# A change to a kernel

A Trainium2 kernel in Tile. Each change is traced through the code before it is run; then its result is given, and at the end why.

## The inputs

From the reference program:

~~~python
D_MODEL = 1024
BATCH = 1
SEQ = 256
DEPTH = 2
BLOCK = 128
A_HEADS = 8
A_HEAD_DIM = 64
A_WIDTH = A_HEADS * A_HEAD_DIM
DILATED = ((128, 1), (512, 4), (2048, 16))
B_WIDTH = D_MODEL - A_WIDTH
SCONV_WIDTH = 3
IN_SPLITS = (A_WIDTH, A_WIDTH, A_WIDTH, B_WIDTH, B_WIDTH, B_WIDTH)
IN_WIDTH = sum(IN_SPLITS)
RET_HEADS = 4
RET_KDIM = D_MODEL // RET_HEADS
RET_VDIM = 2 * D_MODEL // RET_HEADS
RET_CHUNK = 128
ROPE_BASE = 10000.0
D_FF = 2816
FFN_CONV_WIDTH = 3
EPS = 1e-6
N_EVEN = (DEPTH + 1) // 2
N_ODD = DEPTH // 2
CHUNK = 64
N_A = DEPTH // 2
N_B = DEPTH - N_A
POOL_WINDOWS = (2, 4, 8, 16)
N_POOL = len(POOL_WINDOWS)
POOL_GD = D_MODEL // N_POOL
N_HEADS = 8
QK_NOPE = 128
QK_ROPE = 64
V_DIM = 128
Q_RANK = 384
KV_RANK = 256
ROPE_THETA = 10000.0
ATTN_SCALE = 1.0 / math.sqrt(QK_NOPE + QK_ROPE)
Q_BLOCK = 128
N_GROUPS = 4
EXPERTS_PER_GROUP = 8
N_EXPERTS = N_GROUPS * EXPERTS_PER_GROUP
TOP_K = 2
D_EXPERT = 512
ROW_BLOCK = 256
_drawn_inputs = setup_inputs
def setup_inputs(seed=0):
    out = dict(first_inputs(seed))
    for name, value in second_inputs(seed + 1).items():
        if name != "x":
            out[name + "_2"] = value
    return out
def setup_inputs(seed=0):
    import zlib
    import numpy as np
    out = dict(_drawn_inputs(seed))
    spreads = {}
    factors = {'even_q_gain': 4.707,
     'even_k_gain': 4.775,
     'pool_norm_2': 3.025,
     'pool_b_2': 3.457,
     'pool_scale_2': 2.744,
     'kv_in_norm_2': 8.0,
     'kv_norm_2': 8.0,
     'attn_norm_2': 8.0,
     'q_norm_2': 8.0,
     'router_group_b_2': 21.436,
     'router_expert_b_2': 3.86,
     'final_norm_2': 8.104}
    for name, (base, spread) in spreads.items():
        noise = np.random.default_rng([zlib.crc32(name.encode()), seed]).standard_normal(out[name].shape)
        drawn = base * np.exp(spread * noise) if base else spread * noise
        out[name] = __import__('jax').numpy.asarray(drawn.astype(out[name].dtype))
    for name, factor in factors.items():
        out[name] = (out[name] * factor).astype(out[name].dtype)
    return out
~~~

## The kernel

This version passes the check below. Parts that the changes do not touch are left out, as marked.

~~~python
import math
from contextlib import ExitStack
import numpy as np
import concourse.bass as bass
import concourse.tile as tile
from concourse import mybir
from concourse._compat import with_exitstack
F32 = mybir.dt.float32
F32R = mybir.dt.float32r
I32 = mybir.dt.int32
BF16 = mybir.dt.bfloat16
AF = mybir.ActivationFunctionType
OP = mybir.AluOpType
AX = mybir.AxisListType
PSUM = bass.MemoryType.PSUM
P = 128
S = 256
NT = S // P
D = 1024
KT = D // P
EPS = 1e-6
N_FB = 22
# ... lines 23 to 26 left out
RSQRT_MAGIC = float(0x5F3759DF)
RING = 12
RING_ELEMS = 2048
GRAN = 512
NW = 5
# ... lines 32 to 34 left out
for _name, _w in (("even_norm", 8), ("q_gain", 1), ("k_gain", 1), ("sconv", 12), ("odd_norm", 8),
# ... lines 36 to 43 left out
for _name, _w in (("tri", 128), ("slot", 128), ("lnc", 384),
                  ("mask", 384), ("cos", 64), ("sin", 64), ("ebase", 32), ("pbase", 16),
                  ("i4", 4), ("i8", 8)):
    CONSTS[_name] = (_n, _w)
    _n += _w
NCONST = _n
POOL_WINDOWS = (2, 4, 8, 16)
PW = 144
class Ring:
    def __init__(self, nc, pool, chunks):
# ... lines 54 to 60 stand in the diff
            w = src.shape[-1]
            self.nc.sync.dma_start(t[:, :w], src)
            self.tiles[self.n] = t
            self.n += 1
    def get(self, c, oldest):
        self.load_to(oldest + RING)
        return self.tiles[c]
class Split:
    def __init__(self, nc, ring, pool, granules):
        self.nc, self.ring, self.pool, self.gr = nc, ring, pool, granules
# ... lines 71 to 76 left out
        self.oldest.append(granules[-1][0] + 1)
    def hi(self):
        chunk, off, size, gain = self.gr[self.n_hi]
        raw = self.ring.get(chunk, self.oldest[self.n_lo])[:, off:off + size]
        hi = self.pool.tile([P, GRAN], F32R, name="whi", tag="whi", bufs=NW)
        lo = self.pool.tile([P, GRAN], F32R, name="wlo", tag="wlo", bufs=NW)
        if gain is None:
            self.nc.scalar.copy(hi[:, :size], raw)
        else:
            self.nc.scalar.activation(hi[:, :size], raw, AF.Copy, scale=gain)
        self.out[self.n_hi] = (hi, lo, raw)
        self.n_hi += 1
    def lo(self):
        gain, size = self.gr[self.n_lo][3], self.gr[self.n_lo][2]
        hi, lo, raw = self.out[self.n_lo]
        V = self.nc.vector
        if gain is None:
            V.tensor_tensor(lo[:, :size], raw, hi[:, :size].bitcast(F32), op=OP.subtract)
        else:
            V.scalar_tensor_tensor(lo[:, :size], raw, gain, hi[:, :size].bitcast(F32),
                                   op0=OP.mult, op1=OP.subtract)
        self.n_lo += 1
        self.ring.load_to(self.oldest[self.n_lo] + RING)
    def to(self, n):
        while self.n_lo < min(n, len(self.gr)):
            if self.n_hi == self.n_lo:
                self.hi()
            self.lo()
    def fill(self):
        self.to(self.done + NW)
    def step(self):
        while self.n_lo < self.n_hi:
            self.lo()
        for _ in range(2):
            if self.n_hi < min(self.done + NW, len(self.gr)):
                self.hi()
    def get(self):
# ... lines 114 to 117 left out
        self.out.pop(i - 1, None)
# ... lines 119 to 121 left out
class Net:
    def __init__(self, ctx, tc, io, out, stop=None):
        self.tc, self.nc, self.io, self.out, self.stop = tc, tc.nc, io, out, stop
        self.keep = ctx.enter_context(tc.tile_pool(name="keep", bufs=1))
# ... lines 126 to 133 left out
        self.sp = None
    def tick(self):
        self.t += 1
        for fn in self.due.pop(self.t, []):
            fn()
        if self.sp:
            self.sp.step()
    def after(self, n, fn):
        self.due.setdefault(self.t + n, []).append(fn)
    def chain(self, *fns, wait=1):
        for i, fn in enumerate(fns):
            self.after(wait + i, fn)
    def drain(self):
        while self.due:
            self.tick()
# ... lines 149 to 154 left out
    def t2(self, i, shape, dt=F32):
        return self.ph.tile(shape, dt, name=f"t2_{i}", tag=f"t2_{i}")
    def t1(self, i, shape, dt=F32):
        return self.ph.tile(shape, dt, name=f"t1_{i}", tag=f"t1_{i}")
# ... lines 159 to 165 left out
    def cst(self, name):
        o, w = CONSTS[name]
        return self.const[:, o:o + w]
    def mm3(self, out, lh, ll, rh, rl, start=False, stop=False):
        mm = self.nc.tensor.matmul
        mm(out, lh, rh, start=start, stop=False, skip_group_check=True)
        mm(out, lh, rl, start=False, stop=False, skip_group_check=True)
        mm(out, ll, rh, start=False, stop=stop, skip_group_check=True)
    def mm(self, out, l, r, start=True, stop=True):
# ... lines 175 to 191 stand in the diff
                                           op0=OP.mult, op1=OP.mult)
            else:
# ... lines 194 to 200 stand in the diff
                                  scale=1.0 / math.sqrt(D), accum_out=self.ssq[:, half, tt:tt + 1])
    def squares(self, tt):
        for half in range(2):
            self.square_sum(tt, half)
# ... lines 205 to 216 stand in the diff
        rb = self.small("rb", [P, S])
        st = {}
        def diag():
            for tt in range(NT):
                nc.vector.tensor_scalar(d[:, tt, :], self.ident, r[:, tt:tt + 1], None, op0=OP.mult)
        def product():
            st["ps"] = self.spare
            for tt in range(NT):
                self.mm(st["ps"][:, tt * P:(tt + 1) * P], self.ones, d[:, tt, :])
        def copy():
            nc.scalar.copy(rb, st["ps"][:, :S])
            done(rb)
        diag()
        self.chain(product, copy)
    def hi_lo(self, hi, lo, src, gain=None):
        self.to_hi(hi, src, gain)
        self.to_lo(lo, hi, src, gain)
    def to_hi(self, hi, src, gain=None):
        if gain is None:
            self.nc.scalar.copy(hi, src)
        else:
            self.nc.scalar.activation(hi, src, AF.Copy, scale=gain)
    def to_lo(self, lo, hi, src, gain=None):
        if gain is None:
            self.nc.vector.tensor_tensor(lo, src, hi.bitcast(F32), op=OP.subtract)
        else:
            self.nc.vector.scalar_tensor_tensor(lo, src, gain, hi.bitcast(F32), op0=OP.mult, op1=OP.subtract)
# ... lines 244 to 246 left out
    def split_bank(self, hl, ps, b, gain, lo):
        hi, lw = hl
        for k in range(2):
# ... lines 250 to 252 left out
            if lo:
                self.to_lo(lw[:, kt, :], hi[:, kt, :], src, g)
            else:
                self.to_hi(hi[:, kt, :], src, g)
# ... lines 257 to 263 left out
    def close(self, acc, blocks, block, turn, later=True, squares=False):
        self.drain()
# ... lines 266 to 268 left out
        for tt in range(NT):
            self.residual(tt, 0, acc[tt][0])
            if squares:
# ... lines 272 to 276 left out
        for tt in range(NT):
            self.residual(tt, 1, acc[tt][1])
            if squares:
                self.square_sum(tt, 1)
        rest()
        if later:
            self.drain()
# ... lines 284 to 286 left out
    def split_turn(self, gain):
        hl = self.parts()
        banks = [self.pb() for _ in range(4)]
        self.spare = banks[3]
        def turn(half):
            self.turn_half(banks, half)
            a, b = 2 * half, 2 * half + 1
            for i in (a, b):
                self.split_bank(hl, banks[i], i, gain, False)
            self.split_bank(hl, banks[a], a, gain, True)
# ... lines 297 to 305 stand in the diff
        def add(arr, i, granules, glist):
            c = len(chunks)
            chunks.append(arr[i])
            for off, size, gain in granules:
                glist.append((c, off, size, gain))
        four = [(i * GRAN, GRAN, None) for i in range(4)]
        by_half = [four[i] for i in (0, 2, 1, 3)]
        for i in range(6):
            add(io["w_qkv"], i, four, g1)
# ... lines 315 to 325 left out
        self.pool_chunk = len(chunks)
        add(io["pool_w"], 0, four, g1)
        self.moe_first = [len(chunks)]
        for e in range(N_E // 2):
            self.moe_chunks(chunks, 0, e)
# ... lines 331 to 340 left out
        self.moe_first.append(len(chunks))
        for e in range(N_E // 2):
            self.moe_chunks(chunks, 1, e)
        self.ring = Ring(self.nc, self.ringp, chunks)
        self.sp1 = Split(self.nc, self.ring, self.wp, g1)
        self.sp2 = Split(self.nc, self.ring, self.wp, g2)
    def ffn_chunks(self, add, glist, l):
# ... lines 348 to 350 left out
        def down(j):
            if not dn:
                add(io["f_dn"], l * (N_FB // 2) + j // 2,
                    [four[i] for i in (0, 2, 1, 3)] if j == N_FB - 2 and l == 0 else four, dn)
            glist.append(dn.pop(0))
            glist.append(dn.pop(0))
        for j in range(N_FB):
            add(io["f_up"], l * N_FB + j, four, glist)
            if j >= LAG:
                down(j - LAG)
        for j in range(N_FB - LAG, N_FB):
            down(j)
    def moe_chunks(self, chunks, l, pair):
        io = self.io
        for w, k in (("e_gate", 8), ("e_up", 8), ("e_down", 4)):
            for i in range(2):
                for e in (2 * pair, 2 * pair + 1):
                    src = io[w][l, e].rearrange("(p k) f -> p (k f)", k=k)
                    chunks.append(src[:, i * 2048:(i + 1) * 2048])
    def start(self):
# ... lines 371 to 376 left out
        self.ssq = self.keep.tile([P, 2, NT], F32, name="ssq")
        for tt in range(NT):
            nc.sync.dma_start(self.x[:, tt, :], io["x"][0, tt * P:(tt + 1) * P, :])
        nc.sync.dma_start(self.cols, io["cols"])
        d = self.t1(0, [P, P], I32)
# ... lines 382 to 385 left out
        self.sp = self.sp1
        self.ring.load_to(2)
# ... lines 388 to 392 left out
    def router_consts(self):
        nc, io = self.nc, self.io
        self.rw, self.rbias = [], []
        for l in range(2):
# ... lines 397 to 402 left out
            self.rw.append(w)
            self.rbias.append(b)
    def by_512(self, bank, xh, xl, steps=True):
        ps = [bank() for _ in range(NT)]
        for kt in range(KT):
            wh, wl = self.sp.get()
            for tt in range(NT):
                ts = slice(tt * P, (tt + 1) * P)
                self.mm3(ps[tt], xh[:, kt, ts], xl[:, kt, ts], wh, wl, start=kt == 0, stop=kt == KT - 1)
            self.sp.used()
            self.tick()
        return ps
    def proj_half(self, acc, half, block, first, last):
        h, l, i = block
        wh, wl = self.sp.get()
        for tt in range(NT):
            ts = slice(tt * P, (tt + 1) * P)
            self.mm3(acc[tt][half], h[:, i, ts], l[:, i, ts], wh, wl, start=first, stop=last)
        self.sp.used()
    def out_proj(self, acc, blocks, first=True):
        for n, block in enumerate(blocks):
            for half in range(2):
                self.proj_half(acc, half, block, first and n == 0, False)
                self.tick()
    def out_last(self, acc, blocks, gain):
        hl, turn = self.split_turn(gain)
        self.close(acc, 2, lambda half, n: self.proj_half(acc, half, blocks[n], False, n == 1), turn)
        return hl
    def softmax(self, ps, scale, bias, s):
        V, A = self.nc.vector, self.nc.scalar
# ... lines 433 to 435 left out
        def maxima():
            V.scalar_tensor_tensor(s, ps[:, :3 * P], scale, bias, op0=OP.mult, op1=OP.add)
            for tt, (a, b) in enumerate(spans):
                V.tensor_reduce(m[:, tt:tt + 1], s[:, a:b], axis=AX.X, op=OP.max, negate=True)
        def exps():
            for tt, (a, b) in enumerate(spans):
                A.activation(s[:, a:b], s[:, a:b], AF.Exp, bias=m[:, tt:tt + 1], accum_out=den[:, tt:tt + 1])
        def scaled():
            V.reciprocal(den, den)
            for tt, (a, b) in enumerate(spans):
                V.tensor_scalar(s[:, a:b], s[:, a:b], den[:, tt:tt + 1], None, op0=OP.mult)
        return maxima, exps, scaled
    def transposed_probs(self, s, bank, t):
        st = {}
# ... lines 450 to 453 left out
        return product, lambda: self.nc.scalar.copy(t, st["ps"][:, :3 * P])
    def even(self, hl):
        nc, V, A = self.nc, self.nc.vector, self.nc.scalar
        xh, xl = hl
        sp = self.sp
        st = {}
# ... lines 460 to 472 left out
        self.chain(*self.norms(st), squared)
        qk = []
        def squares(i):
            for tt in range(NT):
                st[i, tt] = self.t2(5 + tt, [P, 512])
                A.activation(st[i, tt], qk[i][tt], AF.Square)
# ... lines 479 to 481 left out
        def factors():
# ... lines 483 to 485 left out
            V.tensor_scalar(hs, hs, EPS, None, op0=OP.add)
            f = self.rsqrt(hs.rearrange("p a b c -> p (a b c)"), 32, "h").rearrange(
# ... lines 488 to 498 left out
        def head_t(i, b):
# ... lines 500 to 504 left out
            self.after(1, lambda: A.activation(qkT[i][:, 2 * b:2 * b + 2, :], ps.rearrange("p (a t) -> p a t", a=2),
                                               AF.Copy, scale=self.col(("q_gain", "k_gain")[i])))
        qk.append(self.by_512(self.pa, xh, xl))
        self.chain(lambda: squares(0), lambda: sums(0))
        qk.append(self.by_512(self.pa, xh, xl))
        self.chain(lambda: squares(1), lambda: sums(1), factors, lambda: normed(0), lambda: normed(1),
# ... lines 511 to 513 left out
        def evac_v():
            for tt in range(NT):
                A.activation(v[:, tt, :], vps[tt], AF.Copy, scale=st["r"][:, tt:tt + 1])
# ... lines 517 to 520 left out
        def head(h):
# ... lines 522 to 526 left out
            s = self.t2(h % 3, [P, 3 * P])
            t = self.t2(3 + h % 2, [P, 3 * P])
# ... lines 529 to 537 left out
            steps = [*self.softmax(ps, 0.125, self.cst("lnc"), s), *self.transposed_probs(s, self.pa, t), values]
            if h % 2:
                steps += [lambda: self.to_hi(av["h"][:, pr, :], av[pr][:, :S]),
                          lambda: self.to_lo(av["l"][:, pr, :], av["h"][:, pr, :], av[pr][:, :S])]
            self.chain(*steps)
        def conv(i, pc, pg):
            c1, t, y = (self.t1(n, [P, S]) for n in range(3))
            z = zs[i % 2]
            def gated():
                V.tensor_tensor(t, pc[:, S:2 * S], c1, op=OP.mult)
                V.tensor_tensor(z[:, 2:], t, rb2, op=OP.mult)
            def taps():
                V.scalar_tensor_tensor(y, z[:, 1:S + 1], self.col("sconv", 4 + i), y, op0=OP.mult, op1=OP.add)
                V.scalar_tensor_tensor(y, z[:, 0:S], self.col("sconv", i), y, op0=OP.mult, op1=OP.add)
            def gate():
                V.tensor_tensor(y, y, st["rb"], op=OP.mult)
                V.tensor_tensor(y, pg[:, :S], y, op=OP.mult)
            self.chain(lambda: A.copy(c1, pc[:, 0:S]), gated,
                       lambda: A.activation(y, z[:, 2:], AF.Copy, scale=self.col("sconv", 8 + i)),
                       taps, gate, lambda: self.to_hi(bh[:, i, :], y),
                       lambda: self.to_lo(bl[:, i, :], bh[:, i, :], y))
        for h in range(8):
            self.after(4 + 3 * h, lambda h=h: head(h))
        for i in range(4):
            pc, pg = self.pb(), self.pb()
            for kt in range(KT):
                wh, wl = sp.get()
# ... lines 565 to 568 left out
                sp.used()
                self.tick()
            conv(i, pc, pg)
        acc = [[self.pa(), self.pb()] for _ in range(NT)]
        self.out_proj(acc, [(bh, bl, i) for i in range(3)])
        for i in range(3):
            self.out_proj(acc, [(av["h"], av["l"], i)], first=False)
        return self.out_last(acc, [(bh, bl, 3), (av["h"], av["l"], 3)], "ffn_norm0")
    def ffn(self, l, hl, early, late=None):
        nc, V, A = self.nc, self.nc.vector, self.nc.scalar
        xh, xl = hl
        sp = self.sp
        us = [self.w4(t, [P, 2, S + 2]) for t in "abc"]
        for u in us:
            nc.gpsimd.memset(u[:, :, 0:2], 0.0)
        early()
        acc = [[self.pa() for _ in range(2)] for _ in range(NT)]
        hid, st = {}, {}
        self.chain(*self.norms(st), lambda: self.row_bcast(st["r"], lambda rb: st.update(rb=rb)), wait=2)
        t0 = self.t
        def conv(tap, gv, j):
# ... lines 590 to 617 stand in the diff
                wh, wl = sp.get()
                for k in range(2):
                    kt = 2 * g + k
                    for gv in range(2):
                        c = slice((2 * k + gv) * P, (2 * k + gv + 1) * P)
                        self.mm3(ps[:, gv * S:(gv + 1) * S], wh[:, c], wl[:, c], xh[:, kt, :], xl[:, kt, :],
                                 start=kt == 0 and gv == 0, stop=kt == KT - 1)
                sp.used()
                self.tick()
# ... lines 627 to 640 stand in the diff
            for half in range(2):
                wh, wl = ws[half]
                self.mm3(acc[tt][half], h[:, i, ts], lo[:, i, ts], wh, wl, stop=True)
            for half in range(2):
                self.residual(tt, half, acc[tt][half])
                self.square_sum(tt, half)
        sp.used()
    def retention_consts(self):
        self.rot = self.w4("f", [P, 4, S])
        self.nc.gpsimd.dma_start(self.rot[:, 0:2, :], self.io["rot"])
# ... lines 651 to 653 left out
    def retention(self, hl):
        nc, V, A = self.nc, self.nc.vector, self.nc.scalar
        xh, xl = hl
        sp = self.sp
        acc = [[self.pa() for _ in range(2)] for _ in range(NT)]
        st = {}
# ... lines 660 to 662 left out
        self.chain(*self.norms(st), lambda: self.row_bcast(st["r"], got_rb), wait=2)
        oT = {}
        def o_t(h, o, b):
            ps = self.pb()
            for k in range(2):
                for tt in range(NT):
                    self.transpose(ps[:, k * S + tt * P:k * S + (tt + 1) * P],
                                   o[:, tt, (2 * b + k) * P:(2 * b + k + 1) * P])
            def part(lo):
                for k in range(2):
                    kb = 2 * b + k
                    src, g = ps[:, k * S:(k + 1) * S], self.col("gn", 4 * h + kb)
                    if lo:
                        self.to_lo(oT[h][1][:, kb, :], oT[h][0][:, kb, :], src, g)
                    else:
                        self.to_hi(oT[h][0][:, kb, :], src, g)
            self.chain(lambda: part(False), lambda: part(True))
        for h in range(4):
            pq, pk = self.pb(), self.pb()
            for kt in range(KT):
                wh, wl = sp.get()
# ... lines 684 to 688 left out
                sp.used()
                self.tick()
            qk = self.w4("a", [P, 2, 2, S])
            def rotated(i, ps):
                t = [self.t2(2 * i + j, [P, 2, S]) for j in range(2)]
# ... lines 694 to 701 left out
            self.chain(*rotated(0, pq), *rotated(1, pk))
            pv = self.by_512(self.pb, xh, xl)
            v = self.w4("c", [P, NT, 512])
            for tt in range(NT):
                self.after(1, lambda tt=tt, v=v, pv=pv:
                           A.activation(v[:, tt, :], pv[tt], AF.Copy, scale=st["r"][:, tt:tt + 1]))
# ... lines 708 to 712 left out
            sc = self.t2(4, [P, 3 * P])
# ... lines 714 to 719 left out
            for tt in range(NT):
                self.after(1, lambda tt=tt, sg=sg, pg=pg:
                           A.activation(sg[:, tt, :], pg[tt], AF.Silu, scale=st["r"][:, tt:tt + 1]))
            po = [self.pb() for _ in range(NT)]
            self.mm(po[0], sc[:, 0:P], v[:, 0, :])
            self.mm(po[1], sc[:, P:S], v[:, 0, :], stop=False)
            self.mm(po[1], sc[:, S:], v[:, 1, :], start=False)
            mv = self.small("gn_mv", [P, NT, 2])
            var = self.small("gn_v", [P, NT])
            o = self.w4("g", [P, NT, 512])
            def stats(po=po, mv=mv):
                for tt in range(NT):
# ... lines 732 to 752 stand in the diff
        return self.out_last(acc, [(*oT[3], i) for i in (2, 3)], "ffn_norm1")
    def pool_consts(self):
        nc, io = self.nc, self.io
        self.win = [self.w4("d", [P, 4, PW]), self.w4("e", [P, 4, P])]
        nc.gpsimd.dma_start(self.win[0], io["win"][:, :4 * PW].rearrange("p (g t) -> p g t", g=4))
        nc.gpsimd.dma_start(self.win[1], io["win"][:, 4 * PW:].rearrange("p (g t) -> p g t", g=4))
        self.ps_row = self.w4("g", [P, D])
        nc.gpsimd.dma_start(self.ps_row, io["pool_scale"].to_broadcast([P, D]))
        row, scale = self.t2(6, [2, 512]), self.w4("h", [2, 512])
        nc.gpsimd.dma_start(row, io["pool_b"][0].rearrange("(h g) c -> h (g c)", h=2))
        nc.gpsimd.dma_start(scale, io["pool_scale"][0].rearrange("(h c) -> h c", h=2))
        nc.gpsimd.tensor_tensor(row, row, scale, op=OP.mult)
        self.bias = self.w4("f", [2, 2, 512], F32R)
        self.pick = self.t1(2, [2, 2, P], F32R)
        def split():
            self.hi_lo(self.bias[:, 0, :], self.bias[:, 1, :], row)
            for half in range(2):
                nc.scalar.activation(self.pick[:, half, :], self.ones[0:2, :], AF.Copy,
                                     scale=self.ident[0:2, half:half + 1])
        self.after(20, split)
    def pool_weights(self):
        raw = self.ring.tiles[self.pool_chunk].rearrange("p (g k c) -> p g k c", g=4, k=2)
        scale = self.ps_row.rearrange("p (g c) -> p g c", g=4)
        for k in range(2):
            self.nc.gpsimd.tensor_tensor(raw[:, :, k, :], raw[:, :, k, :], scale, op=OP.mult)
    def pool(self):
        nc, V = self.nc, self.nc.vector
        win = self.win
        acc = [[self.pa() for _ in range(2)] for _ in range(NT)]
        for tt in range(NT):
            for half in range(2):
                for i in range(2):
                    self.mm(acc[tt][half], self.pick[:, half, :], self.bias[:, i, :], start=i == 0, stop=False)
        banks = [self.pb() for _ in range(4)]
        for tt in range(NT):
            V.tensor_scalar(win[tt], win[tt], self.rstd(tt), None, op0=OP.mult)
# ... lines 789 to 796 left out
        for b in range(4):
            for lo in (False, True):
                self.split_bank(hl, banks[b], b, "pool_norm", lo)
        turn = self.route_turn(0)
        for half in range(2):
            for g in range(2):
                wh, wl = self.sp.get()
                for tt in range(NT):
                    ts = slice(tt * P, (tt + 1) * P)
                    for k in range(2):
                        c = slice(k * 256, (k + 1) * 256)
                        kt = 4 * half + 2 * g + k
                        self.mm3(acc[tt][half][:, g * 256:(g + 1) * 256], hl[0][:, kt, ts], hl[1][:, kt, ts],
                                 wh[:, c], wl[:, c], stop=k == 1)
                    if g:
                        self.residual(tt, half, acc[tt][half])
# ... lines 813 to 815 left out
                self.sp.used()
                self.sp.step()
        self.sp = None
        turn(1)()
    def route_turn(self, l):
# ... lines 821 to 823 left out
        def turn(half):
# ... lines 825 to 827 left out
            for b in (2 * half, 2 * half + 1):
                dst = self.xT[half][:, 2 * (b % 2):2 * (b % 2) + 2, :]
                src = banks[b].rearrange("p (a t) -> p a t", a=2)
                self.nc.scalar.copy(dst, src)
# ... lines 832 to 836 left out
        for tt in range(NT):
# ... lines 838 to 840 left out
    def route(self, l):
        nc, V, A = self.nc, self.nc.vector, self.nc.scalar
        self.logits(1)
        ps = self.lps
        r = self.rstd()
        self.xg = self.ph.tile([P, NT, KT, P], F32, name="xg", tag="x8b")
        for tt in range(NT):
            A.activation(self.xg[:, tt], self.x[:, tt, :].rearrange("t (p k) -> t k p", k=KT), AF.Copy,
                         scale=r[:, tt:tt + 1])
        lg = self.small("lg", [P, NT, 36])
        for tt in range(NT):
# ... lines 852 to 868 left out
        def group_exp():
            V.tensor_tensor(ex, gl, gm[:, :, None].to_broadcast([P, NT, 4]), op=OP.subtract)
            A.activation(ex, ex, AF.Exp)
# ... lines 872 to 879 left out
        for c in range(2):
# ... lines 881 to 893 left out
            hots.append(hot)
            tops.append(m)
# ... lines 896 to 902 left out
        V.tensor_tensor(b3, hots[0], hots[1], op=OP.add)
        V.tensor_tensor(b3, b3, gw, op=OP.mult)
        ps, tot = self.pa(), self.pa()
# ... lines 906 to 908 left out
        for tt in range(NT):
# ... lines 910 to 920 left out
    def weights(self):
        V, A = self.nc.vector, self.nc.scalar
        ghot, ex, tops, tot = self.late
        d = tops[1]
        V.tensor_tensor(d, tops[1], tops[0], op=OP.subtract)
        V.tensor_tensor(d, d, ghot, op=OP.mult)
        e2 = self.small("e2", [P, NT])
        V.tensor_reduce(e2, d, axis=AX.X, op=OP.add)
        A.activation(e2, e2, AF.Exp)
        A.preload_act_table(AF.Silu)
        den = self.small("den", [P, NT])
        V.tensor_reduce(den, ex, axis=AX.X, op=OP.add)
        t = self.small("e2p", [P, NT])
        V.tensor_scalar(t, e2, 1.0, None, op0=OP.add)
        V.tensor_tensor(den, den, t, op=OP.mult)
# ... lines 936 to 944 left out
        over = self.small("over", [1, 1], I32)
        V.tensor_scalar(over, cmax, float(CAP), None, op0=OP.is_gt)
        return over
    def hot(self, place):
        V = self.nc.vector
        hot = self.t1(1, [P, NT, P])
        t = self.t1(0, [P, NT, P])
        slot = self.cst("slot")
        for tt in range(NT):
            V.tensor_scalar(t[:, tt, :], slot, place[:, 2 * tt:2 * tt + 1], None, op0=OP.is_equal)
        for tt in range(NT):
# ... lines 956 to 971 left out
    def shares(self, place, t=2):
        V = self.nc.vector
        b = self.t2(0, [P, 4, P])
# ... lines 975 to 978 left out
        w = self.t1(t, [P, NT, P])
        V.tensor_tensor(w, b[:, 0:4:2, :], b[:, 1:4:2, :], op=OP.add)
        return w
    def shares_t(self, w, i):
        ps = self.pb()
        for tt in range(NT):
            self.transpose(ps[:, tt * P:(tt + 1) * P], w[:, tt, :])
        wT = self.t2(4 + i % 3, [P, S])
        self.nc.scalar.copy(wT, ps[:, :S])
        return wT
    def hidden(self, pg, pu):
        s = self.t2(1, [P, 512])
        self.nc.scalar.activation(s, pg, AF.Silu)
        h = self.t2(2, [P, 4, P])
# ... lines 993 to 995 left out
    def hidden_t(self, h):
        ps = self.pb()
        for k in range(4):
            self.transpose(ps[:, k * P:(k + 1) * P], h[:, k, :])
        hT = self.t2(3, [P, 4, P])
        self.nc.scalar.copy(hT, ps.rearrange("p (k s) -> p k s", k=4))
        return hT
    def overflow(self, l, over, i):
        nc, V = self.nc, self.nc.vector
# ... lines 1005 to 1007 left out
        with self.tc.If(rv > 0):
            V.tensor_copy(place, self.place.rearrange("p t c -> p (t c)"))
            with self.tc.For_i(0, N_E, 2) as e0:
# ... lines 1011 to 1017 left out
                for rnd in range(1, S // CAP):
# ... lines 1019 to 1022 left out
                    for wn in ("e_gate", "e_up"):
# ... lines 1024 to 1030 left out
                        gu.append(ps)
# ... lines 1032 to 1049 left out
    def moe(self, l):
        nc, V, A, T = self.nc, self.nc.vector, self.nc.scalar, self.nc.tensor
# ... lines 1052 to 1054 left out
        acc = [[self.pa() for _ in range(2)] for _ in range(NT)]
        xg, wT, y = {}, {}, {}
        def part(i, tt, c):
            self.mm(acc[tt][c], wT[i][:, tt * P:(tt + 1) * P], y[i][:, c * 512:(c + 1) * 512],
# ... lines 1059 to 1063 left out
        for i in range(n_pair):
            g = xg.pop(i)
            c0 = base + 12 * i
            more = i + 1 < n_pair
# ... lines 1068 to 1070 left out
            if more and i:
                hot = self.hot(self.places[:, i + 1, :])
            for m in range(2):
                ps = self.pb()
                for b in range(2):
                    n = c0 + 4 * m + 2 * b
                    t = [self.ring.get(n + e, n) for e in range(2)]
# ... lines 1078 to 1082 left out
                gu.append(ps)
                if m == 0 and i == 0:
                    hot = self.hot(self.places[:, i + 1, :])
                    wT[i] = self.shares_t(w, i)
            if more:
                w = self.shares(self.places[:, i + 1, :])
            h = self.hidden(*gu)
            if more:
                xg[i + 1] = self.gather(l, hot, "ab"[(i + 1) % 2])
            if i:
                for tt in range(NT):
# ... lines 1094 to 1099 stand in the diff
                t = [self.ring.get(n + e, n) for e in range(2)]
                for k in range(2):
                    for c in range(2):
                        for e in range(2):
                            self.mm(py[c][64 * e:64 * e + 64, :], hT[:, 2 * b + k, 64 * e:64 * e + 64],
                                    t[e][:, k * 1024 + c * 512:k * 1024 + (c + 1) * 512],
                                    start=b + k == 0, stop=b + k == 2)
            y[i] = self.w4("cd"[i % 2], [P, D])
            A.copy(y[i][:, 0:512], py[0])
            V.tensor_copy(y[i][:, 512:], py[1])
            if i == OVER_AT:
# ... lines 1111 to 1118 stand in the diff
                    part(last, tt, half)
            self.close(acc, 1, block, turn)
            return hl
        fin = self.w4("e", [P, D])
        nc.gpsimd.dma_start(fin, self.io["final_norm"][None, :].to_broadcast([P, D]))
        for tt in range(NT):
            for c in range(2):
                part(last, tt, c)
                self.residual(tt, c, acc[tt][c])
            self.squares(tt)
            r = self.rstd(tt)
# ... lines 1130 to 1135 left out
        V = self.nc.vector
        V.tensor_tensor(t[0], x1, cos, op=OP.mult)
        V.tensor_tensor(t[1], x2, sin, op=OP.mult)
        V.tensor_tensor(t[2], x2, cos, op=OP.mult)
        V.tensor_tensor(t[3], x1, sin, op=OP.mult)
        V.tensor_tensor(o1, t[0], t[1], op=OP.subtract)
        V.tensor_tensor(o2, t[2], t[3], op=OP.add)
    def mla(self, hl):
        nc, V, A = self.nc, self.nc.vector, self.nc.scalar
        sp = self.sp
        ts = [slice(t * P, (t + 1) * P) for t in range(NT)]
        cos = self.cst("cos").rearrange("p (t d) -> p t d", t=NT)
        sin = self.cst("sin").rearrange("p (t d) -> p t d", t=NT)
        A.preload_act_table(AF.Exp)
        xh, xl = hl
        st = {}
        self.chain(*self.norms(st), wait=2)
        def down(n):
            ps = [self.pa() for _ in range(NT)]
            for kt in range(KT):
                wh, wl = sp.get()
                for tt in range(NT):
                    self.mm3(ps[tt][:, :n], xh[:, kt, ts[tt]], xl[:, kt, ts[tt]], wh[:, :n], wl[:, :n],
                             start=kt == 0, stop=kt == KT - 1)
                sp.used()
                self.tick()
# ... lines 1162 to 1180 stand in the diff
                bank["ps"] = self.pb()
                for i, k in enumerate(kts):
                    for tt in range(NT):
                        self.transpose(bank["ps"][:, i * S + tt * P:i * S + (tt + 1) * P],
                                       outs[tt][:, k * P:(k + 1) * P])
            def his():
                for i, k in enumerate(kts):
                    self.to_hi(hi[:, k, :], bank["ps"][:, i * S:(i + 1) * S], self.col(gain, k))
            def los():
                for i, k in enumerate(kts):
                    self.to_lo(lo[:, k, :], hi[:, k, :], bank["ps"][:, i * S:(i + 1) * S], self.col(gain, k))
            return product, his, los
        pc = down(320)
        c2 = self.t2(0, [P, NT, 256])
# ... lines 1195 to 1197 left out
        kr = self.small("oh", [P, NT, 64])
        krd = self.small("diag", [P, NT, 2, 64])
        krT = self.small("rb", [P, S])
        rt = [self.t1(i, [P, NT, 32]) for i in range(4)]
        def rope_key():
            self.rope(kr[:, :, 0:32], kr[:, :, 32:64], krd[:, :, 0, 0:32], krd[:, :, 0, 32:64], cos, sin, rt)
            V.tensor_copy(krd[:, :, 1, :], krd[:, :, 0, :])
        def turn_key():
            st["kr"] = self.pb()
            for tt in range(NT):
                self.transpose(st["kr"][:, ts[tt]], krd[:, tt].rearrange("p a d -> p (a d)"))
        def raw_key():
# ... lines 1210 to 1216 stand in the diff
        a1, a2, a3 = turned(cq, (0, 1), *cqT, "q_norm")
        b1, b2, b3 = turned(cq, (2,), *cqT, "q_norm")
        def both(*fns):
            return lambda: [f() for f in fns]
        self.chain(*normed(pq, 384, "q", cq), a1, both(a2, b1), both(a3, b2), b3)
        kT, v, qT = [], [], []
        def evac(dst, ps):
            self.after(1, lambda: A.copy(dst, ps.rearrange("p (a t) -> p a t", a=2)))
        for g in range(2):
            t = self.w4("de"[g], [P, 4, S])
            ps = [self.pb() for _ in range(2)]
            for k in range(2):
                wh, wl = sp.get()
# ... lines 1230 to 1233 left out
                sp.used()
# ... lines 1235 to 1237 left out
            kT.append(t)
        for g in range(2):
            t = self.w4("fg"[g], [P, NT, 512])
            ps = [self.pb() for _ in range(NT)]
            for k in range(2):
                wh, wl = sp.get()
                for tt in range(NT):
                    self.mm3(ps[tt], cT[0][:, k, ts[tt]], cT[1][:, k, ts[tt]], wh, wl, start=k == 0, stop=k == 1)
                sp.used()
# ... lines 1247 to 1249 left out
            v.append(t)
        pr = [self.pa() for _ in range(NT)]
        for k in range(3):
            wh, wl = sp.get()
            for tt in range(NT):
                self.mm3(pr[tt], cqT[0][:, k, ts[tt]], cqT[1][:, k, ts[tt]], wh, wl, start=k == 0, stop=k == 2)
            sp.used()
            self.tick()
        qr = [self.t2(3 + tt, [P, 512]) for tt in range(NT)]
        qrT = self.w4("a", [P, 4, S])
        def rope_q(tt):
# ... lines 1261 to 1264 left out
            t = [self.t1(i, [P, 8, 32]) for i in range(4)]
# ... lines 1266 to 1273 left out
        self.chain(lambda: rope_q(0), lambda: rope_q(1))
        def q_part(g):
            if g == 0:
                st["q"] = self.w4("h", [P, 4, S])
            dst = st["q"][:, 2 * g:2 * g + 2, :] if g < 2 else self.t2(1 + g, [P, 2, S])
            qT.append(dst)
            ps = self.pa()
            for ks in ((0, 1), (2,)):
                wh, wl = sp.get()
# ... lines 1283 to 1287 left out
                sp.used()
# ... lines 1289 to 1295 left out
        def head(h):
# ... lines 1297 to 1299 left out
            q2, k2 = qrT[p0:p0 + 64, h // 2, :], krT[p0:p0 + 64, :]
# ... lines 1301 to 1304 left out
            s = self.t2(h % 3, [P, 3 * P])
            t = self.t2(5 + h % 2, [P, 3 * P])
# ... lines 1307 to 1315 left out
            self.chain(*self.softmax(ps, 1.0 / math.sqrt(192.0), self.cst("mask"), s),
                       *self.transposed_probs(s, self.pb, t), values,
                       lambda: self.to_hi(st["oh"][:, h, :], bank["o"][:, :S]),
                       lambda: self.to_lo(st["ol"][:, h, :], st["oh"][:, h, :], bank["o"][:, :S]))
# ... lines 1320 to 1327 left out
        acc = [[self.pa() for _ in range(2)] for _ in range(NT)]
        for h in range(6):
# ... lines 1330 to 1333 left out
            self.out_proj(acc, [(st["oh"], st["ol"], h)], first=h == 0)
        turn = self.route_turn(1)
        self.close(acc, 2, lambda half, n: self.proj_half(acc, half, (st["oh"], st["ol"], 6 + n), False, n == 1),
                   turn, later=False, squares=True)
        self.sp = None
    def dump(self):
        for tt in range(NT):
            self.nc.sync.dma_start(self.out[0, tt * P:(tt + 1) * P, :], self.x[:, tt, :])
    def run(self):
        hl = self.start()
        hl = self.even(hl)
        if self.stop == "A":
# ... lines 1346 to 1411 left out
def _layout(inputs):
# ... lines 1413 to 1417 left out
    cols = {
# ... lines 1419 to 1422 left out
        "odd_norm": by_p(a["odd_norm"][0][:, None]),
# ... lines 1424 to 1430 left out
    for l in range(2):
        cols[f"ffn_norm{l}"] = by_p(a["ffn_norm"][l][:, None])
        cols[f"conv{l}"] = a["ffn_conv_w"][l].reshape(3, 44, P).transpose(2, 0, 1)
# ... lines 1434 to 1457 left out
    up = a["ffn_w_up"].reshape(2, KT, P, 2, N_FB, P).transpose(0, 4, 2, 1, 3, 5)
    io["f_up"] = up.reshape(2 * N_FB, P, 2048)
# ... lines 1460 to 1492 left out
~~~

## The check

Each version is built for the chip and then run in the instruction-level simulator with its race detector on. The run must end, and the outputs must be finite and agree with the reference within bounds. A version can fail by a data race, a semaphore race, a deadlock, NaN or inf, wrong values, a read of memory that it has not written, or a refusal by the build. The simulator fills memory that was never written with NaN and refuses most reads of bytes that still belong to an earlier tile. Tile gives a tile its slot at its first write; tiles of one tag take their slots in the order in which the code first writes them, while other ready work may be reordered; a deadlock over slots is found when the kernel is built.

## Change 1, to the kernel above

~~~diff
--- before.py
+++ after.py
@@ -54,7 +54,9 @@
         self.nc, self.pool, self.chunks = nc, pool, chunks
         self.tiles = {}
         self.n = 0
+        self.unread = len(chunks)
     def load_to(self, n):
+        n = min(n, self.unread + RING)
         while self.n < min(n, len(self.chunks)):
             src = self.chunks[self.n]
             t = self.pool.tile([P, RING_ELEMS], F32, name="ring", tag="ring", bufs=RING)
@@ -175,17 +177,17 @@
         self.nc.tensor.matmul(out, l, r, start=start, stop=stop, skip_group_check=True)
     def transpose(self, out, x):
         self.nc.tensor.transpose(out, x, self.ident)
-    def rsqrt(self, v, n, tag):
+    def rsqrt_steps(self, v, n, tag):
         V = self.nc.vector
         y = self.small("rq_y" + tag, [P, n], I32)
         h = self.small("rq_h" + tag, [P, n])
         t = self.small("rq_t" + tag, [P, n])
         r = self.small("rq_r" + tag, [P, n])
-        V.tensor_scalar(y, v.bitcast(I32), 1, None, op0=OP.arith_shift_right)
-        V.tensor_scalar(h, v, -0.5, None, op0=OP.mult)
-        V.tensor_scalar(y, y, -1.0, RSQRT_MAGIC, op0=OP.mult, op1=OP.add)
-        a = y.bitcast(F32)
-        for i in range(3):
+        def guess():
+            V.tensor_scalar(y, v.bitcast(I32), 1, None, op0=OP.arith_shift_right)
+            V.tensor_scalar(h, v, -0.5, None, op0=OP.mult)
+            V.tensor_scalar(y, y, -1.0, RSQRT_MAGIC, op0=OP.mult, op1=OP.add)
+        def newton(a):
             if n <= 4:
                 for c in range(n):
                     V.scalar_tensor_tensor(t[:, c:c + 1], a[:, c:c + 1], a[:, c:c + 1], h[:, c:c + 1],
@@ -194,7 +196,11 @@
                 V.tensor_tensor(t, a, a, op=OP.mult)
                 V.tensor_tensor(t, t, h, op=OP.mult)
             V.scalar_tensor_tensor(r, t, 1.5, a, op0=OP.add, op1=OP.mult)
-            a = r
+        return r, (guess, lambda: newton(y.bitcast(F32)), lambda: newton(r), lambda: newton(r))
+    def rsqrt(self, v, n, tag):
+        r, steps = self.rsqrt_steps(v, n, tag)
+        for step in steps:
+            step()
         return r
     def square_sum(self, tt, half):
         self.nc.scalar.activation(self.junk(), self.x[:, tt, half * 512:(half + 1) * 512], AF.Square,
@@ -205,12 +211,21 @@
     def residual(self, tt, half, ps):
         xs = self.x[:, tt, half * 512:(half + 1) * 512]
         self.nc.vector.tensor_tensor(xs, ps, xs, op=OP.add)
-    def rstd(self, tt=None):
+    def rstd_steps(self, tt=None):
         tag, ts = ("n", slice(0, NT)) if tt is None else (f"n{tt}", slice(tt, tt + 1))
         n = ts.stop - ts.start
         v = self.small("rs_v" + tag, [P, n])
-        self.nc.vector.scalar_tensor_tensor(v, self.ssq[:, 0, ts], EPS, self.ssq[:, 1, ts], op0=OP.add, op1=OP.add)
-        return self.rsqrt(v, n, tag)
+        r, (guess, *more) = self.rsqrt_steps(v, n, tag)
+        def first():
+            self.nc.vector.scalar_tensor_tensor(v, self.ssq[:, 0, ts], EPS, self.ssq[:, 1, ts],
+                                                op0=OP.add, op1=OP.add)
+            guess()
+        return r, (first, *more)
+    def rstd(self, tt=None):
+        r, steps = self.rstd_steps(tt)
+        for step in steps:
+            step()
+        return r
     def row_bcast(self, r, done):
         nc = self.nc
         d = self.small("diag", [P, NT, P])
@@ -297,9 +312,8 @@
             return lambda: self.split_bank(hl, banks[b], b, gain, True)
         return hl, turn
     def norms(self, st):
-        def root():
-            st["r"] = self.rstd()
-        return lambda: self.squares(0), lambda: self.squares(1), root
+        st["r"], (a, b, c, d) = self.rstd_steps()
+        return (lambda: (self.squares(0), self.squares(1)), lambda: None, lambda: (a(), b()), lambda: (c(), d()))
     def plan(self):
         io = self.io
         chunks, g1, g2 = [], [], []
@@ -590,28 +604,31 @@
             return self.col(f"conv{l}", tap * 44 + gv * N_FB + j)
         def act(j, ps):
             u = us[j % 3]
-            y = self.t2(j % 2, [P, 2, S])
-            s = self.t1(j % 2, [P, S])
-            h = self.t2(2 + j % 4, [P, 2, 1, S], F32R)
-            hid[j] = (h[:, 0], h[:, 1], 0)
+            y, s, h = [], [], []
             def scaled():
                 V.tensor_tensor(u[:, :, 2:], ps.rearrange("p (a t) -> p a t", a=2),
                                 st["rb"][:, None, :].to_broadcast([P, 2, S]), op=OP.mult)
             def tap2():
+                y.append(self.t2(j % 2, [P, 2, S]))
                 for gv in range(2):
-                    A.activation(y[:, gv, :], u[:, gv, 2:], AF.Copy, scale=conv(2, gv, j))
+                    A.activation(y[0][:, gv, :], u[:, gv, 2:], AF.Copy, scale=conv(2, gv, j))
             def taps(gv):
-                V.scalar_tensor_tensor(y[:, gv, :], u[:, gv, 1:S + 1], conv(1, gv, j), y[:, gv, :],
+                V.scalar_tensor_tensor(y[0][:, gv, :], u[:, gv, 1:S + 1], conv(1, gv, j), y[0][:, gv, :],
                                        op0=OP.mult, op1=OP.add)
-                V.scalar_tensor_tensor(y[:, gv, :], u[:, gv, 0:S], conv(0, gv, j), y[:, gv, :],
+                V.scalar_tensor_tensor(y[0][:, gv, :], u[:, gv, 0:S], conv(0, gv, j), y[0][:, gv, :],
                                        op0=OP.mult, op1=OP.add)
             def silu():
-                A.activation(s, y[:, 0, :], AF.Silu)
+                s.append(self.t1(j % 2, [P, S]))
+                A.activation(s[0], y[0][:, 0, :], AF.Silu)
                 taps(1)
+            def hi():
+                h.append(self.t2(2 + j % 4, [P, 2, 1, S], F32R))
+                hid[j] = (h[0][:, 0], h[0][:, 1], 0)
+                self.to_hi(h[0][:, 0, 0, :], s[0])
             self.chain(scaled, tap2, lambda: taps(0), silu,
-                       lambda: V.tensor_tensor(s, s, y[:, 1, :], op=OP.mult),
-                       lambda: self.to_hi(h[:, 0, 0, :], s), lambda: self.to_lo(h[:, 1, 0, :], h[:, 0, 0, :], s),
-                       wait=max(1, t0 + 8 - self.t))
+                       lambda: V.tensor_tensor(s[0], s[0], y[0][:, 1, :], op=OP.mult),
+                       hi, lambda: self.to_lo(h[0][:, 1, 0, :], h[0][:, 0, 0, :], s[0]),
+                       wait=max(1, t0 + 9 - self.t))
         for j in range(N_FB):
             ps = self.pb()
             for g in range(4):
@@ -627,14 +644,15 @@
             act(j, ps)
             if j >= LAG:
                 self.out_proj(acc, [hid.pop(j - LAG)], first=j == LAG)
-        last = [hid.pop(j) for j in sorted(hid)]
         if l == 0:
-            self.out_proj(acc, last[:-2], first=False)
-            return self.out_last(acc, last[-2:], "odd_norm")
+            self.out_proj(acc, [hid[N_FB - 3]], first=False)
+            self.drain()
+            return self.out_last(acc, [hid[j] for j in range(N_FB - 2, N_FB)], "odd_norm")
         late()
-        self.out_proj(acc, last[:-1], first=False)
+        self.out_proj(acc, [hid[N_FB - 3]], first=False)
         self.drain()
-        h, lo, i = last[-1]
+        self.out_proj(acc, [hid[N_FB - 2]], first=False)
+        h, lo, i = hid[N_FB - 1]
         ws = [sp.get() for _ in range(2)]
         for tt in range(NT):
             ts = slice(tt * P, (tt + 1) * P)
@@ -732,21 +750,22 @@
                     b = self.small("gn_st", [P, 6], bufs=2)
                     V.bn_stats(b, po[tt])
                     V.bn_aggr(mv[:, tt, :], b)
-            def root(mv=mv, var=var):
+            rs, (guess, *more) = self.rsqrt_steps(var, NT, "g")
+            def root(mv=mv, var=var, guess=guess):
                 V.tensor_scalar(var, mv[:, :, 1], EPS, None, op0=OP.add)
-                st["rs"] = self.rsqrt(var, NT, "g")
+                guess()
             def centred(po=po, mv=mv, o=o, sg=sg):
                 for tt in range(NT):
                     V.scalar_tensor_tensor(o[:, tt, :], po[tt], mv[:, tt, 0:1], sg[:, tt, :],
                                            op0=OP.subtract, op1=OP.mult)
-            def scaled(o=o, h=h):
+            def scaled(o=o, rs=rs):
                 for tt in range(NT):
-                    A.activation(o[:, tt, :], o[:, tt, :], AF.Copy, scale=st["rs"][:, tt:tt + 1])
+                    A.activation(o[:, tt, :], o[:, tt, :], AF.Copy, scale=rs[:, tt:tt + 1])
             def first_t(h=h, o=o):
                 oT[h] = tuple(self.w4(t, [P, 4, S], F32R) for t in ("hb" if h < 3 else "af"))
                 o_t(h, o, 0)
-            self.chain(stats, root, centred, scaled, first_t, lambda h=h, o=o: o_t(h, o, 1),
-                       wait=5 if h < 3 else 1)
+            self.chain(stats, root, more[0], centred, *more[1:], scaled, first_t, lambda h=h, o=o: o_t(h, o, 1),
+                       wait=2 if h < 3 else 1)
             if h:
                 self.out_proj(acc, [(*oT[h - 1], i) for i in range(4)], first=h == 1)
         self.out_proj(acc, [(*oT[3], i) for i in range(2)], first=False)
@@ -1094,6 +1113,11 @@
                     for c in range(2):
                         part(i - 1, tt, c)
             hT = self.hidden_t(h)
+            if not more and l == 0:
+                self.ring.unread = c0 + 8
+                self.sp = self.sp2
+                self.sp.fill()
+                self.ring.unread = len(self.ring.chunks)
             py = [self.pb() for _ in range(2)]
             for b in range(2):
                 n = c0 + 8 + 2 * b
@@ -1111,8 +1135,6 @@
                 self.overflow(l, over, i + 2)
         last = n_pair - 1
         if l == 0:
-            self.sp = self.sp2
-            self.sp.fill()
             hl, turn = self.split_turn(None)
             def block(half, n):
                 for tt in range(NT):
@@ -1162,19 +1184,21 @@
             return ps
         def normed(ps, n, tag, outs):
             ss = self.small("ml_s" + tag, [P, NT])
-            f = {}
             def squares():
                 for tt in range(NT):
                     A.activation(self.junk()[:, :n], ps[tt][:, :n], AF.Square, scale=st["r"][:, tt:tt + 1],
                                  accum_out=ss[:, tt:tt + 1])
-            def roots():
+            r, (guess, *more, last) = self.rsqrt_steps(ss, NT, "m" + tag)
+            def first():
                 V.tensor_scalar(ss, ss, 1.0 / n, EPS, op0=OP.mult, op1=OP.add)
-                f["f"] = self.rsqrt(ss, NT, "m" + tag)
-                V.tensor_tensor(f["f"], f["f"], st["r"], op=OP.mult)
+                guess()
+            def end():
+                last()
+                V.tensor_tensor(r, r, st["r"], op=OP.mult)
             def scaled():
                 for tt in range(NT):
-                    A.activation(outs[tt], ps[tt][:, :n], AF.Copy, scale=f["f"][:, tt:tt + 1])
-            return squares, roots, scaled
+                    A.activation(outs[tt], ps[tt][:, :n], AF.Copy, scale=r[:, tt:tt + 1])
+            return squares, first, *more, end, scaled
         def turned(outs, kts, hi, lo, gain):
             bank = {}
             def product():
@@ -1210,7 +1234,7 @@
             for tt in range(NT):
                 A.activation(kr[:, tt, :], pc[tt][:, 256:320], AF.Copy, scale=st["r"][:, tt:tt + 1])
         self.chain(*normed(pc, 256, "c", cn), *turned(cn, (0, 1), *cT, "kv_norm"))
-        self.chain(raw_key, rope_key, turn_key, lambda: A.copy(krT, st["kr"][:, :S]), wait=4)
+        self.chain(raw_key, rope_key, turn_key, lambda: A.copy(krT, st["kr"][:, :S]), wait=8)
         pq = down(384)
         cq = [self.t2(1 + tt, [P, 384]) for tt in range(NT)]
         cqT = [self.w4("b", [P, 3, S], F32R), self.w4("c", [P, 3, S], F32R)]
~~~

### Trace

1. The hunks, in order.
   - `Ring` gains `unread`, and `load_to` caps at `unread + RING`.
   - `rsqrt` becomes four closures (`guess` and three `newton`) on the same `rq_*` tiles. `rstd` is split likewise.
   - `norms` goes from three steps to four.
   - `ffn.act` makes `y`, `s` and `h` inside later steps, sets `hid[j]` in `hi`, and waits for `t0 + 9`. The tail indexes `hid` by `N_FB - 3` to `N_FB - 1`.
   - `retention`'s group-norm chain grows from six entries to nine. Its wait goes from 5 to 2 for h < 3 and stays 1 for h = 3.
   - `moe` fills `sp2` before the last pair's down products.
   - `mla.normed` returns six steps instead of three, and the `raw_key` chain waits 8 instead of 4.

2. Ring cap. With the last pair at `c0`, `moe_chunks` adds 12 chunks per pair, so sp2's first chunk is `c0 + 12`. Can the fill evict a down chunk not yet read? `unread = c0 + 8` caps loading at `c0 + 20`, exclusive. Chunk `c0 + 19` takes the slot of `c0 + 7`, the last gate/up chunk, whose matmuls are emitted in the `for m` loop before this point. The fill of 5 granules touches chunks `c0 + 12` and `c0 + 13`, both below the cap, so `self.tiles[c]` exists. The down loop then calls `get(n + e, n)`: at `n = c0 + 8` it loads to `c0 + 20`, and at `n = c0 + 10` to `c0 + 22`, taking the slots of `c0 + 8` and `c0 + 9`, whose readers were emitted in the trip before. Closed.

3. Newton steps. `newton(r)` reads and writes `r` exactly as the old `a = r` trips did: trip 1 uses `y`, trips 2 and 3 use `r`. The writers of `t` and `h` come first, inside `guess` and the same step. Values are unchanged. The tiles are now named at closure time, but a slot is taken at the first write, so a `tile()` call moved earlier takes no slot by itself.

4. `norms` in `ffn`. With wait=2 the four steps fall at t0+2 to t0+5, `row_bcast` at t0+6, `product` at t0+7 and `copy` at t0+8, where `rb` is stored. The first `scaled` is at t0+9 through `t0 + 9 - self.t` (act(0) is called at t0+4, wait 5). The new constant matches.

5. `ffn` hid. For j=0, `scaled` is at t0+9, `hi` at t0+14 and `lo` at t0+15. The value of `LAG` is on a left-out line; the three tail names `N_FB - 3` to `N_FB - 1` fit 3. With that value, act(3) is at t0+16 and `hid.pop(0)` follows it, after `lo`. For j=1 the call is at t0+8, with `hi` at t0+14. For j=21, called at T, `hi` is at T+6 and `lo` at T+7. Block 18 takes the ticks to T+2, block 19 to T+4, and both branches then call `drain()` before touching `hid[21]`. Block 20 was called at T-6 and had its `lo` at T+1. The tail holds.

6. `retention`, h < 3. The chain is `stats, root, more[0], centred, *more[1:], scaled, first_t, o_t(1)`. `steps` holds four closures, so `more` has three and the chain has nine entries. With wait=2 they fall at t+2 to t+10: `first_t` at t+9, `o_t(1)` at t+10. The old chain had six entries from t+5, with `first_t` at t+9 and `o_t(1)` at t+10. The end is unmoved.

7. `retention`, h = 3, wait=1. Let t be the tick count at the chain call. The entries fall thus: `stats` t+1, `root` t+2, `more[0]` t+3, `centred` t+4, two newtons t+5 and t+6, `scaled` t+7, `first_t` t+8, `o_t(1)` t+9. `first_t` calls `o_t(h, o, 0)`, which only transposes and then chains `part(False)` one tick later and `part(True)` two ticks later: `to_hi` for blocks 0 and 1 at t+9, `to_lo` at t+10. For blocks 2 and 3 they come at t+10 and t+11.

8. Who reads these? After the chain call comes `self.out_proj(acc, [(*oT[h - 1], i) for i in range(4)], ...)`: 4 blocks of 2 halves, one `tick()` each, so 8 ticks, t+1 to t+8. Next is `self.out_proj(acc, [(*oT[3], i) for i in range(2)], first=False)`. `oT[3]` was stored at t+8, so no KeyError arises. Its first `proj_half`, for i=0 half 0, is emitted before tick t+9 and reads `h[:, 0, ts]` and `l[:, 0, ts]`.

9. Have those bytes been written under that name? `to_hi` into `oT[3][0][:, 0, :]` is emitted in tick t+9, after that matmul, and `to_lo` in t+10, after half 1's as well. Does anything drain in between? The hunk's context prints both lines adjacent, and `proj_half` goes straight from `sp.get()` to `mm3`. The Trainium skill's TensorE page states that a matmul computes from its stationary operand `lhsT`; here that is the unwritten tile. Dependencies follow emission order, so the later write cannot be the source of this read.

10. The old chain tested against the same count: `first_t` at t+5, parts for block pair 0 at t+6 and t+7, for pair 1 at t+7 and t+8. All four writes were emitted by t+8, exactly before the read. Three added entries break that margin.

11. What stands in those bytes? The tiles carry tags "a" and "f" in `w4`, earlier used by `qk` ("a") and `rot` ("f"). A read ahead of any write of the new tile therefore finds another tile's data or unwritten memory.

12. `mla`, same test. `normed(pc, ...)` is six steps: `squares`, `first`, two newtons, `end`, `scaled`. With `turned` that makes nine, t+1 to t+9, `los` last. `down(384)` supplies eight ticks, so `los` into `cT[1]` is still pending when the kT loop starts. That loop's matmul lines (1230 to 1233) are left out, so its operands are not printed. The v loop, which does print `cT[1]`, comes later. This is at most a second fault of the same kind, and it comes after retention.

13. Weighing: the ring cap, `norms` and `ffn` counts close. The read of `oT[3]` ahead of its writes is fixed by emission order, so it holds on every schedule and comes first in the run. The forecast is a refused read of memory that the tile has not written. The remaining doubt is whether the builder itself objects first to a tile that is read before its first write.

Verdict before the run: it reads memory that it has not written, or goes out of bounds (chance of passing: 4 in 100).

### Result

The version read memory that it had not written, or went out of bounds.

~~~text
RuntimeError: Attempt to read data for sbuf tensor w4a_5595 (id: 1014) accessed memory that's potentially conflicting with
  - w4a_5283 (line 156, id: 946)
~~~

## Trying a fix

Step 9 found it: w4a_5595 is likely `oT[3][0]`, read over w4a_5283, an older "a" tile (`w4` is left out). The writes need draining first. Step 12's `cT[1]` slips alike; so, likely, does `cqT`: `a3` is ninth, `b3` tenth, against about eight ticks. Both get drains.

~~~diff
--- before.py
+++ after.py
@@ -769,4 +769,5 @@
             if h:
                 self.out_proj(acc, [(*oT[h - 1], i) for i in range(4)], first=h == 1)
+        self.drain()
         self.out_proj(acc, [(*oT[3], i) for i in range(2)], first=False)
         return self.out_last(acc, [(*oT[3], i) for i in (2, 3)], "ffn_norm1")
@@ -1237,4 +1238,5 @@
         self.chain(raw_key, rope_key, turn_key, lambda: A.copy(krT, st["kr"][:, :S]), wait=8)
         pq = down(384)
+        self.drain()
         cq = [self.t2(1 + tt, [P, 384]) for tt in range(NT)]
         cqT = [self.w4("b", [P, 3, S], F32R), self.w4("c", [P, 3, S], F32R)]
@@ -1273,4 +1275,5 @@
                 self.after(1, lambda t=t, tt=tt, ps=ps[tt]: V.tensor_copy(t[:, tt, :], ps))
             v.append(t)
+        self.drain()
         pr = [self.pa() for _ in range(NT)]
         for k in range(3):
~~~

The retention drain emits t+9 to t+11, so every part of `oT[3]` precedes its reads. In `mla` the first drain emits `los` and the rest of the key chain before the kT loop, the second emits `b3` before the `pr` loop. The Newton steps stay spread. The new risk is the changed order of `pb()` banks in `mla`, and a slip in a left-out line; the banks' readers wait on nothing later, so this weighs little. Chance of passing: 85 in 100.

The patched version passed the check.

The pass confirms that emitting the pending writes before their readers ends the refused read. It was not run on a chip. The patch cures the fault and keeps the split Newton steps, but gives up matmuls that could be emitted between the chains' last entries. The three drains ran together, so the pass alone does not tell which one ended the refused read; that it was the one in `retention` rests on the tick count of steps 7 to 9. The two drains in `mla` were not tested alone, so neither is proven needed; the one before `pr` rests on a guess at the ticks in left-out lines.

## Why change 1 failed

The deciding rule comes from the code: instructions are emitted in Python order, and outside a run-time loop a write emitted later cannot feed an earlier read. Before the change, the six-entry chain protected the same `out_proj` lines. A chip would be harmed too (not run): the matmul would add products of old bytes to `acc`, since no write of `oT[3]` precedes it.

The trace in hindsight. The forecast was right. Steps 7 to 9 decided it, and step 10's old count, writes done by t+8, also recounts.

Step 5 took `LAG` as 3, and step 2 took the sp2 chunks to begin at `c0 + 12`; both rest on left-out lines. So does step 12's suspicion about the kT loop. The patched version drains before that loop, which puts `los` ahead of it, but the pass does not show that the reads failed without it.

The result settles step 13's doubt, whether the builder would object first: the reported error is a refused read. It also settles step 11: the bytes belonged to an earlier tag "a" tile.

To carry over. When a tick-scheduled chain is split into more entries, count the tick of each write against the ticks before the first reader of the same bytes is emitted, separately for the last loop trip where the reader follows with no extra work.
